# A change to a kernel

A Trainium2 kernel in Tile for eight cores. Each change is traced through the code before it is run; then its result is given, and at the end why.

## The inputs

From the reference program:

~~~python
D_MODEL = 1024
BATCH = 1
SEQ = 1024
DEPTH = 2
N_META = 16
CONV_CH = 512
CONV_K = 31
ATT_HEADS = 8
HEAD_DIM = 64
ATT_WIDTH = ATT_HEADS * HEAD_DIM
IDX_HEADS = 8
IDX_DIM = 64
TOPK_MAX = 256
Q_BLOCK = 128
ROPE_THETA = 10000.0
AB_SPLIT_WIDTHS = (CONV_CH, CONV_CH, ATT_WIDTH, ATT_WIDTH, ATT_WIDTH, IDX_HEADS * IDX_DIM, IDX_DIM, IDX_HEADS)
RNN_WIDTH = 1280
RNN_BLOCKS = 10
RNN_BLOCK_W = RNN_WIDTH // RNN_BLOCKS
RNN_CONV_K = 4
RG_C = 8.0
N_GROUPS = 4
EXPERTS_PER_GROUP = 8
N_EXPERTS = N_GROUPS * EXPERTS_PER_GROUP
TOP_K_INNER = 2
D_EXPERT = 512
EXPERT_BLOCK = 128
LN_EPS = 1e-5
DN_ALPHA = (2 * DEPTH) ** 0.25
DN_BETA = (8 * DEPTH) ** -0.25
N_EVEN = (DEPTH + 1) // 2
N_ODD = DEPTH // 2
kernel_name = 'hybrid_conv_dsa_rglru_hmoe'
~~~

The reference program's inputs, by name, type and shape, before any split over the cores:

~~~text
x: bfloat16 [1, 1024, 1024]
meta_tokens: bfloat16 [16, 1024]
ab_w_in: bfloat16 [1, 1024, 3144]
ab_conv_w: bfloat16 [1, 31, 512]
ab_conv_b: bfloat16 [1, 512]
ab_ln_g: bfloat16 [1, 512]
ab_ln_b: bfloat16 [1, 512]
ab_w_out: bfloat16 [1, 1024, 1024]
c_w_in: bfloat16 [1, 1024, 2560]
c_conv_w: bfloat16 [1, 4, 1280]
c_conv_b: bfloat16 [1, 1280]
c_gate_a_w: bfloat16 [1, 10, 128, 128]
c_gate_a_b: bfloat16 [1, 1280]
c_gate_x_w: bfloat16 [1, 10, 128, 128]
c_gate_x_b: bfloat16 [1, 1280]
c_lambda: bfloat16 [1, 1280]
c_w_out: bfloat16 [1, 1280, 1024]
moe_router_group_w: bfloat16 [2, 1024, 4]
moe_router_group_b: bfloat16 [2, 4]
moe_router_expert_w: bfloat16 [2, 1024, 32]
moe_router_expert_b: bfloat16 [2, 32]
moe_w_gate: bfloat16 [2, 32, 1024, 512]
moe_w_up: bfloat16 [2, 32, 1024, 512]
moe_w_down: bfloat16 [2, 32, 512, 1024]
ln_mix_g: bfloat16 [2, 1024]
ln_mix_b: bfloat16 [2, 1024]
ln_ffn_g: bfloat16 [2, 1024]
ln_ffn_b: bfloat16 [2, 1024]
~~~

## The kernel

This version passes the check below. Parts that the changes do not touch are left out, as marked.

~~~python
import numpy as np
import concourse.bass as bass
from concourse import mybir
from concourse.kernels.custom_comms.mesh import tile_mesh_allgather_device, tile_mesh_alltoall_device
BF = mybir.dt.bfloat16
F = mybir.dt.float32
I32 = mybir.dt.int32
ALU = mybir.AluOpType
ACT = mybir.ActivationFunctionType
AX = mybir.AxisListType
RG = [list(range(8))]
ALPHA = float(4.0 ** 0.25)
NEG = -1.0e30
ES = 12288
def input_shard_spec():
    return {"x": (None, ("core_a", "core_b", "hbm"), None)}
def _consts():
# ... lines 18 to 25 left out
    g = np.concatenate([ident, perm, U, ident * hi, ident * (np.float32(ALPHA) - hi)], axis=1).astype(ml_dtypes.bfloat16)
# ... lines 27 to 35 left out
    rows = []
    for r in range(8):
# ... lines 38 to 41 left out
        rows.append(np.concatenate([np.cos(ang), np.sin(ang) * sg, thr], axis=1))
    return np.ascontiguousarray(g), np.ascontiguousarray(small), np.ascontiguousarray(np.stack(rows), dtype=np.float32)
def kernel(tc, ins, outs):
    nc = tc.nc
    V, S, G, PE, SY = nc.vector, nc.scalar, nc.gpsimd, nc.tensor, nc.sync
# ... lines 47 to 53 left out
    with contextlib.ExitStack() as top:
        pp = top.enter_context(tc.sbuf_pool(name="persist", bufs=1))
        Wbig = pp.tile([128, 4 * ES], BF, name="Wbig")
        Wo = pp.tile([128, 10240], BF, name="Wo")
        cst = pp.tile([128, 640], BF, name="cst")
        identb, permb, Ub = cst[:, 0:128], cst[:, 128:256], cst[:, 256:384]
        aIs = (cst[:, 384:512], cst[:, 512:640])
        onesb = pp.tile([128, 128], BF, name="onesb")
        io16 = pp.tile([128, 640], mybir.dt.float16, name="io16")
        hds = [nc.dram_tensor("k_hd%d" % l, [1040, 1024], BF) for l in range(2)]
        yds = [[nc.dram_tensor("k_yd%d%d" % (l, c), [1040, 512], BF) for c in range(2)] for l in range(2)]
        small = pp.tile([128, 64], F, name="small")
        smallb = pp.tile([128, 32], BF, name="smallb")
        onec = pp.tile([128, 16], F, name="onec")
        eps = pp.tile([128, 1], F, name="eps")
        mhalf = pp.tile([128, 1], F, name="mhalf")
        V.memset(eps[:], 1e-5)
        V.memset(mhalf[:], -0.5)
        wr = pp.tile([128, 2, 8, 36], BF, name="wr")
        brw = pp.tile([128, 2, 36], BF, name="brw")
        pay = pp.tile([128, 1088], BF, name="pay")
        payM = pp.tile([16, 1088], BF, name="payM")
        hT = pp.tile([128, 8, 144], BF, name="hT")
        lg = pp.tile([128, 2, 1024], BF, name="lg")
        def load_w(dst, src):
            SY.dma_start(out=dst, in_=src)
        wq = Wbig[:, 2 * ES:4 * ES].rearrange("p (c k n) -> p c k n", c=6, k=8)
        w_in = ins["ab_w_in"][0].rearrange("(k p) n -> p k n", p=128)
        def expert_dma(l, j, parts=(0, 1, 2)):
            base = j * ES
# ... lines 84 to 89 stand in the diff
        def residual(ps, rows, res):
            for c in range(2):
                for i in range(2):
                    PE.matmul(ps[0:rows, c * 512:(c + 1) * 512], lhsT=aIs[i][0:rows, 0:rows], rhs=res[:, c * 512:(c + 1) * 512], start=(i == 0), stop=False)
        def ln_rows(wp, ps, hb, y=None):
            if y is None:
                y = wp.tile([128, 1024], F, name="y128")[:]
            bs = wp.tile([128, 2, 6], F, name="bs128")
            for i in range(2):
                V.bn_stats(bs[:, i], ps[:, i * 512:(i + 1) * 512])
            mv = wp.tile([128, 2], F, name="mv128")
            V.bn_aggr(mv[:], bs[:].rearrange("p a b -> p (a b)"))
            rsd = wp.tile([128, 1], F, name="rsd128")
            G.tensor_tensor(out=rsd[:], in0=mv[:, 1:2], in1=eps[:], op=ALU.add)
            G.tensor_tensor(out=rsd[:], in0=rsd[:], in1=mhalf[:], op=ALU.pow)
            V.scalar_tensor_tensor(out=y, in0=ps[:, 0:1024], scalar=mv[:, 0:1], in1=lg[:, 0], op0=ALU.subtract, op1=ALU.mult)
            for i in range(2):
                V.scalar_tensor_tensor(out=hb[:, i * 512:(i + 1) * 512], in0=y[:, i * 512:(i + 1) * 512], scalar=rsd[:], in1=lg[:, 1, i * 512:(i + 1) * 512], op0=ALU.mult, op1=ALU.add)
        def ln_meta(wp, ps, hb, y):
            q = wp.tile([16, 4], F, name="lnm")
            S.activation(out=y, in_=ps, func=ACT.Identity, accum_out=q[:, 0:1])
            G.tensor_scalar(out=q[:, 1:2], in0=q[:, 0:1], scalar1=-1.0 / 1024, scalar2=None, op0=ALU.mult)
            S.activation(out=hb, in_=y, func=ACT.Square, bias=q[:, 1:2], accum_out=q[:, 2:3])
# ... lines 113 to 115 left out
            S.activation(out=y, in_=y, func=ACT.Identity, scale=q[:, 2:3], bias=q[:, 3:4])
# ... lines 117 to 124 left out
        with contextlib.ExitStack() as st:
# ... lines 126 to 128 left out
            def sct():
                return psp.tile([128, 1024], F, name="sc")
            def mit():
                return psp.tile([128, 512], F, name="mi", bufs=3)
            MS = psp.tile([128, 512], F, name="ms", bufs=1)
            xo = m0.tile([128, 1024], BF, name="xo")
            xm = m0.tile([16, 1024], BF, name="xm")
# ... lines 136 to 139 left out
            SY.dma_start(out=xo[:], in_=ins["x"][0])
            SY.dma_start(out=wk[:, :, 64:136], in_=w_in[:, :, 3072:3144])
            S.dma_start(out=cst[:], in_=gtab[:, :])
            S.dma_start(out=xm[:], in_=ins["meta_tokens"][:, :])
            S.dma_start(out=rt[:], in_=rtab[bass.ds(pid, 1)].rearrange("o p n -> p (o n)"))
            S.dma_start(out=cwr[0:31, :], in_=ins["ab_conv_w"][0])
            for i, nm in enumerate(("ab_conv_b", "ab_ln_g", "ab_ln_b")):
                S.dma_start(out=cwr[31 + i:32 + i, :], in_=ins[nm][0:1, :])
# ... lines 148 to 150 left out
            io1152 = Wbig[:, 22224:24304].bitcast(F)
            G.iota(io1152, pattern=[[1, 1040]], base=0, channel_multiplier=0, allow_small_or_imprecise_dtypes=True)
            G.iota(io16[:], pattern=[[1, 640]], base=1, channel_multiplier=0, allow_small_or_imprecise_dtypes=True)
            cbias = m0.tile([128, 1040], BF, name="cbias")
            V.memset(onec[:], 1.0)
            V.memset(onesb[:], 1.0)
            KV = Wbig[:, 21072:22224]
            kTm = m0.tile([128, 5, 16], BF, name="kTm")
            vm = m0.tile([16, 512], BF, name="vm")
            qT = m0.tile([128, 4, 144], BF, name="qT")
            qiT = m0.tile([128, 4, 128], BF, name="qiT")
            wif = m0.tile([128, 8], F, name="wif")
            cw = m0.tile([128, 4, 204], BF, name="cw")
# ... lines 164 to 166 left out
            cat = m0.tile([128, 8, 144], BF, name="cat")
            xT = hT
            tp = mit()[:].bitcast(BF).rearrange("p (a b) -> p a b", a=8)
            for k in range(8):
                PE.transpose(tp[:, k], xo[:, k * 128:(k + 1) * 128], identb)
            V.tensor_copy(xT[:, :, 0:128], tp)
            tp = mit()[:].bitcast(BF).rearrange("p (a b) -> p a b", a=8)
            for k in range(8):
                PE.transpose(tp[:, k, 0:16], xm[:, k * 128:(k + 1) * 128], identb[0:16, 0:16])
# ... lines 176 to 178 left out
            DG = Wbig[:, 0:15872].rearrange("p (t k n) -> p t k n", t=4, k=31)
            cwt = mit()[:].bitcast(BF)
            for t in range(4):
                PE.transpose(cwt[:, t * 34:(t + 1) * 34], cwr[:, t * 128:(t + 1) * 128], identb[0:34, 0:34])
# ... lines 183 to 190 left out
            def diag_pool(t):
                G.tensor_tensor(out=DG[:, t], in0=identb.unsqueeze(1).to_broadcast([128, 31, 128]),
                                in1=cwb[:, t, 0:31].unsqueeze(2).to_broadcast([128, 31, 128]), op=ALU.mult)
            def diag_dve(t):
                for k in range(31):
                    V.tensor_scalar(out=DG[:, t, k], in0=identb, scalar1=cwh[:, t, k:k + 1], scalar2=None, op0=ALU.mult)
            diag_pool(2)
            diag_dve(0)
            T12 = m0.tile([128, 1152], F, name="T12")
            rope_n = [0]
            def rope(ps, n, table, adds):
# ... lines 202 to 208 left out
                t1 = T12[:, off:off + 288].rearrange("p (t n) -> p t n", t=2)
                t2 = T12[:, off + 288:off + 576].rearrange("p (t n) -> p t n", t=2)
                cosb = table[:, 0:144].unsqueeze(1).to_broadcast([128, n, 144])
                sinb = table[:, 144:288].unsqueeze(1).to_broadcast([128, n, 144])
# ... lines 213 to 219 left out
                        PE.matmul(ps[:, i * 144:(i + 1) * 144], lhsT=lhs_of(i, k), rhs=xT[:, k, :], start=(k == 0), stop=(k == 7))
            def wcol(c, half):
                return lambda i, k: wq[:, c, k, (half * 2 + i) * 128:(half * 2 + i + 1) * 128]
            ps = sct()
            proj(ps, lambda i, k: wk[:, k, 0:128], 1)
            rope(ps, 1, rt, [(V, KV[:, 512:640].unsqueeze(1), 0, 128), (V, kTm[:, 4:5, :], 128, 144)])
            for half in range(2):
                ps = sct()
                proj(ps, wcol(0, half), 2)
                rope(ps, 2, rt, [(V, KV[:, half * 256:(half + 1) * 256].rearrange("p (t n) -> p t n", t=2), 0, 128),
                                 (V, kTm[:, half * 2:half * 2 + 2, :], 128, 144)])
            pv = mit()
            for k in range(8):
                PE.matmul(pv[:], lhsT=xT[:, k, 0:128], rhs=wq[:, 1, k, :], start=(k == 0), stop=(k == 7))
            S.copy(KV[:, 640:1152], pv[:])
            tile_mesh_allgather_device(tc, KVa[:], KV, "R p f -> S p R f", replica_groups=RG)
            G.tensor_copy(wq[0:1, 5, 0, 0:1], KVa[0:1, 0, 0:1])
# ... lines 237 to 242 stand in the diff
                rope(ps, 2, rt, [(V, qiT[:, half * 2:half * 2 + 2, :], 0, 128)])
            pw = mit()
            for k in range(8):
                PE.matmul(pw[:, 0:8], lhsT=xT[:, k, 0:128], rhs=wk[:, k, 128:136], start=(k == 0), stop=(k == 7))
            V.tensor_scalar(out=wif[:], in0=pw[:, 0:8], scalar1=float(8 ** -0.5 * 64 ** -0.5), scalar2=None, op0=ALU.mult)
            for half in range(2):
                ps = sct()
                proj(ps, wcol(3, half), 2)
                rope(ps, 2, rtq, [(V, qT[:, half * 2:half * 2 + 2, :], 0, 144)])
            diag_pool(3)
            G.tensor_scalar(out=cbias[:], in0=io1152[:, 0:1040], scalar1=rt[:, 288:289], scalar2=NEG, op0=ALU.is_gt, op1=ALU.mult)
            G.memset(cbias[:, 1024:1040], 0.0)
            pv = mit()
            for k in range(8):
                PE.matmul(pv[0:16, :], lhsT=xT[:, k, 128:144], rhs=wq[:, 1, k, :], start=(k == 0), stop=(k == 7))
            S.copy(vm[:], pv[0:16, :])
            SY.dma_start(out=small[:], in_=stab[:, :])
            for l in range(2):
                S.dma_start(out=wr[:, l, :, 0:4], in_=ins["moe_router_group_w"][l].rearrange("(k p) n -> p k n", p=128))
                S.dma_start(out=wr[:, l, :, 4:36], in_=ins["moe_router_expert_w"][l].rearrange("(k p) n -> p k n", p=128))
                S.dma_start(out=brw[:, l, 0:4], in_=ins["moe_router_group_b"][l].partition_broadcast(128))
                S.dma_start(out=brw[:, l, 4:36], in_=ins["moe_router_expert_b"][l].partition_broadcast(128))
            G.tensor_copy(smallb[:], small[:, 0:32])
            acc = m0.tile([128, 1040], F, name="acc")
            pmi = (MS[:, 0:64], mit()[:, 0:64])
            for h in range(8):
                lo = 64 * (h % 2)
                PE.matmul(pmi[h % 2][:, (h // 2) * 16:(h // 2) * 16 + 16], lhsT=qiT[lo:lo + 64, h // 2, :], rhs=kTm[lo:lo + 64, 4, :], start=True, stop=True)
            rm = m0.tile([128, 8, 16], F, name="rm")
            for b in range(2):
                S.activation(out=rm[:, 4 * b:4 * b + 4], in_=pmi[b].rearrange("p (h k) -> p h k", h=4), func=ACT.Relu)
# ... lines 274 to 290 stand in the diff
                proj(pg, wcol(5, half), 2)
                sg = wp.tile([128, 2, 144], F, name="sg")
                S.activation(out=sg[:], in_=pg[:, 0:288].rearrange("p (t n) -> p t n", t=2), func=ACT.Tanh, scale=0.5)
                proj(pa, wcol(4, half), 2)
                p3 = pa[:, 0:288].rearrange("p (t n) -> p t n", t=2)
                for d0, s0, n in ((30, 0, 128), (188, 128, 16)):
                    V.scalar_tensor_tensor(out=cw[:, half * 2:half * 2 + 2, d0:d0 + n], in0=sg[:, :, s0:s0 + n], scalar=1.0, in1=p3[:, :, s0:s0 + n], op0=ALU.add, op1=ALU.mult)
            G.memset(cw[:, :, 158:188], 0.0)
            G.tensor_copy(ah[:], cw[:, :, 128:158])
            tile_mesh_allgather_device(tc, aha[:, 1:9, :], ah[:].rearrange("p t n -> p (t n)"), "R p f -> S p R f", replica_groups=RG)
            G.tensor_copy(aha[:, 0, :].rearrange("p (t n) -> p t n", t=4), cw[:, :, 174:204])
            G.tensor_copy(cw[:, :, 0:30], aha[:, bass.ds(pid, 1), :].rearrange("p o (t n) -> p (o t) n", t=4))
            G.tensor_copy(Wo[0:1, 0:1], cw[0:1, 0, 0:1])
            load_w(Wo[:, 0:8192].rearrange("p (k n) -> p k n", k=8), ins["ab_w_out"][0].rearrange("(k p) n -> p k n", p=128))
            load_ln("ln_mix_g", "ln_mix_b", 0)
            for j in (2, 3):
                hold(Wbig[0:1, j * ES:(j + 1) * ES].rearrange("p (a b) -> p a b", a=3)[:, :, 0:1], cw[0:1, 0, 0:3].unsqueeze(2))
                expert_dma(0, j)
            yc = m0.tile([128, 4, 174], F, name="yc")
            sq = m0.tile([128, 4, 174], F, name="sq")
            of = m0.tile([128, 128], F, name="of")
            G.memset(of[:], 1.0 / 512)
            pcs = []
            for i in range(2):
                pc = mit()
                pcs.append(pc)
                for t in (2 * i, 2 * i + 1):
# ... lines 318 to 330 stand in the diff
                pm = MS[:, 64:238]
                for t in range(4):
                    PE.matmul(pm, lhsT=of[:], rhs=yc[:, t], start=(t == 0), stop=(t == 3))
                mn = m0.tile([128, 174], F, name="mn")
                S.copy(mn[:], pm)
                G.tensor_tensor(out=yc[:], in0=yc[:], in1=mn[:].unsqueeze(1).to_broadcast([128, 4, 174]), op=ALU.subtract)
                G.tensor_tensor(out=sq[:], in0=yc[:], in1=yc[:], op=ALU.mult)
            def conv_out():
                pm2 = MS[:, 238:412]
                for t in range(4):
                    PE.matmul(pm2, lhsT=of[:], rhs=sq[:, t], start=(t == 0), stop=(t == 3))
                rs = m0.tile([128, 174], F, name="mn2")[:]
                S.activation(out=rs, in_=pm2, func=ACT.Identity, bias=eps[:])
                r0 = rt[:, 0:174]
# ... lines 345 to 351 stand in the diff
                    G.tensor_tensor(out=r0, in0=r0, in1=r1, op=ALU.mult)
                G.tensor_tensor(out=yc[:], in0=yc[:], in1=r0.unsqueeze(1).to_broadcast([128, 4, 174]), op=ALU.mult)
                for t in range(4):
                    G.tensor_scalar(out=yc[:, t], in0=yc[:, t], scalar1=cvf[:, t, 1:2], scalar2=cvf[:, t, 2:3], op0=ALU.mult, op1=ALU.add)
            def conv_silu():
                S.activation(out=sq[:], in_=yc[:], func=ACT.Tanh)
                G.tensor_tensor(out=sq[:], in0=sq[:], in1=yc[:], op=ALU.mult)
                for d0, s0, n in ((0, 0, 128), (128, 158, 16)):
                    G.tensor_tensor(out=cat[:, 0:4, d0:d0 + n], in0=sq[:, :, s0:s0 + n], in1=yc[:, :, s0:s0 + n], op=ALU.add)
            mskb = m0.tile([128, 1040], BF, name="mskb")
            lo_t = m0.tile([128, 1], F, name="lo_t")
            rng = m0.tile([128, 1], F, name="rng")
            Rt = m0.tile([128, 16], F, name="Rt")
            mid = m0.tile([128, 1], F, name="mid")
            mm = m0.tile([128, 1], F, name="mm")
# ... lines 367 to 378 stand in the diff
                last = it == NIT - 1
                S.activation(out=junk2, in_=acc[:, 0:512], func=ACT.Sign, scale=-1.0, bias=mid[:], accum_out=scn[:])
                V.tensor_scalar(out=junk, in0=acc[:, 512:1040], scalar1=mid[:], scalar2=0.0, op0=ALU.is_ge, op1=ALU.add, accum_out=cnt[:])
                if 9 <= it <= 12:
                    conv_evict(it - 9)
                elif it == 13:
                    conv_mean()
                V.tensor_tensor(out=mm[:], in0=mid[:], in1=Rt[:, it:it + 1] if last else Rt[:, it + 1:it + 2], op=ALU.subtract)
                V.scalar_tensor_tensor(out=flg[:], in0=cnt[:], scalar=2.0, in1=scn[:], op0=ALU.mult, op1=ALU.is_ge)
                V.scalar_tensor_tensor(out=mid[:], in0=flg[:], scalar=Rt[:, it:it + 1], in1=mm[:], op0=ALU.mult, op1=ALU.add)
                if it == NIT - 5:
                    G.tensor_copy(cbias[:, 0:1], mid[:])
                    wu = mit()
                    for _ in range(12):
                        PE.matmul(wu[:], lhsT=identb, rhs=cbias[:, 0:512], start=True, stop=True)
            V.tensor_scalar(out=mskb[:], in0=acc[:], scalar1=mid[:], scalar2=NEG, op0=ALU.is_lt, op1=ALU.mult)
            expert_dma(0, 1)
            def meta_queries():
                pms = sct()
# ... lines 398 to 402 left out
                for b in range(2):
                    V.tensor_tensor(out=sm8[:, b * 4:b * 4 + 4], in0=pms[0:16, b * 512:b * 512 + 64].rearrange("p (h k) -> p h k", h=4),
                                    in1=small[0:16, 32:48].unsqueeze(1).to_broadcast([16, 4, 16]), op=ALU.add)
                mx8 = m0.tile([16, 8], F, name="mx8")
                V.tensor_reduce(out=mx8[:], in_=sm8[:], axis=AX.X, op=ALU.max)
                V.tensor_tensor(out=sm8[:], in0=sm8[:], in1=mx8[:].unsqueeze(2).to_broadcast([16, 8, 16]), op=ALU.subtract)
                pm8 = m0.tile([16, 8, 16], BF, name="pm8")
                S.activation(out=pm8[:], in_=sm8[:], func=ACT.Exp)
                yield
                V.tensor_reduce(out=mx8[:], in_=pm8[:], axis=AX.X, op=ALU.add)
                V.reciprocal(mx8[:], mx8[:])
                tpb = mit()[:].bitcast(BF)
                for h in range(8):
                    PE.transpose(tpb[0:16, h * 16:(h + 1) * 16], pm8[:, h, :], identb[0:16, 0:16])
# ... lines 417 to 419 left out
                pms = mit()
                for h in range(8):
                    PE.matmul(pms[0:16, h * 64:(h + 1) * 64], lhsT=pmT[:, (h % 2) * 4 + h // 2, :], rhs=vm[:, h * 64:(h + 1) * 64], start=True, stop=True)
                yield
                om = m0.tile([16, 512], BF, name="om")
                for b in range(2):
                    V.tensor_tensor(out=om[:].rearrange("p (t b d) -> p b t d", b=2, d=64)[:, b], in0=pms[0:16, 0:512].rearrange("p (t b d) -> p b t d", b=2, d=64)[:, b],
                                    in1=mx8[:, b * 4:b * 4 + 4].unsqueeze(2).to_broadcast([16, 4, 64]), op=ALU.mult)
                tpa = mit()[:].bitcast(BF)
                for j in range(4):
                    PE.transpose(tpa[:, j * 16:(j + 1) * 16], om[:, j * 128:(j + 1) * 128], identb[0:16, 0:16])
                yield
                V.tensor_copy(cat[:, 4:8, 128:144], tpa[:, 0:64].rearrange("p (t n) -> p t n", t=4))
            oown = m0.tile([128, 512], BF, name="oown")
            pmt, pmo = MS[:, 412:476], mit()[:, 0:64]
            for h in range(8):
                lo = 64 * (h % 2)
                o = (h // 2) * 16
                PE.matmul((pmt, pmo)[h % 2][:, o:o + 16], lhsT=qT[lo:lo + 64, h // 2, 0:128], rhs=kTm[lo:lo + 64, h // 2, :], start=True, stop=True)
            mneg = m0.tile([128, 8, 16], F, name="mneg")
            mmin = m0.tile([128, 8], F, name="mmin")
            for b in range(2):
                V.scalar_tensor_tensor(out=mneg[:, 4 * b:4 * b + 4], in0=(pmt, pmo)[b].rearrange("p (h k) -> p h k", h=4), scalar=-1.0,
                                       in1=mskb[:, 1024:1040].unsqueeze(1).to_broadcast([128, 4, 16]), op0=ALU.mult, op1=ALU.subtract)
            V.tensor_reduce(out=mmin[:], in_=mneg[:], axis=AX.X, op=ALU.min)
            nmx = m0.tile([128, 8], F, name="nmx")
            sm = m0.tile([128, 8], F, name="sm")
            pso = mit()
            def qk(h):
                lo = 64 * (h % 2)
                ps = sct()
# ... lines 451 to 463 stand in the diff
                tpa = mit()[:].bitcast(BF).rearrange("p (a b) -> p a b", a=8)
                for j in range(8):
                    PE.transpose(tpa[:, j], pb[:, j * 128:(j + 1) * 128], identb)
                tpb = MS[:, (h % 2) * 64:64 + (h % 2) * 64].bitcast(BF)
                PE.transpose(tpb[0:16, :], pb[:, 1024:1040], identb)
                V.tensor_copy(pT[:, 0:5], tpa[:, 0:5])
                S.copy(pT[:, 5:8], tpa[:, 5:8])
                S.copy(pT[0:16, 8], tpb[0:16, :])
                return pT
            def pv(h, pT):
# ... lines 474 to 480 stand in the diff
            for h in range(8):
                pb = smax(h, cur[h % 2])
                if h < 6:
                    cur[h % 2] = qk(h + 2)
                pT = transpose_p(h, pb)
# ... lines 486 to 514 stand in the diff
            if srcO is not None:
                tp = psp.tile([128, 8, 128], BF, name="tph")
                for k in range(8):
                    PE.transpose(tp[:, k], srcO[:, k * 128:(k + 1) * 128], identb)
                V.tensor_copy(hT[:, 0:4, 0:128], tp[:, 0:4])
                V.tensor_copy(hT[:, 4:8, 0:128], tp[:, 4:8])
            if srcM is not None:
                tp = psp.tile([128, 8, 128], BF, name="tph")
                for k in range(8):
                    PE.transpose(tp[:, k, 0:16], srcM[:, k * 128:(k + 1) * 128], identb[0:16, 0:16])
                V.tensor_copy(hT[:, :, 128:144], tp[:, :, 0:16])
        def route(wp, psp, l, rows, c0, Gout):
            n = "%d" % rows
            pl = psp.tile([128, 36], F, name="pl")
            for k in range(8):
                PE.matmul(pl[0:rows, :], lhsT=hT[:, k, c0:c0 + rows], rhs=wr[:, l, k, :], start=(k == 0), stop=(k == 7))
            L = wp.tile([rows, 36], F, name="L" + n)
            V.tensor_tensor(out=L[:], in0=pl[0:rows, :], in1=brw[0:rows, l], op=ALU.add)
            mx = wp.tile([rows, 1], F, name="mx" + n)
            V.tensor_reduce(out=mx[:], in_=L[:, 0:4], axis=AX.X, op=ALU.max)
            tg = wp.tile([rows, 4], F, name="tg" + n)
            V.tensor_scalar(out=tg[:], in0=L[:, 0:4], scalar1=mx[:], scalar2=None, op0=ALU.subtract)
            eg = wp.tile([rows, 4], F, name="eg" + n)
            gp = wp.tile([rows, 1], F, name="gp" + n)
            S.activation(out=eg[:], in_=tg[:], func=ACT.Exp, accum_out=gp[:])
            tg2 = wp.tile([rows, 4], F, name="tg2" + n)
            V.tensor_scalar(out=tg2[:], in0=tg[:], scalar1=0.0, scalar2=NEG, op0=ALU.is_lt, op1=ALU.mult)
            el = wp.tile([rows, 4, 8], F, name="el" + n)
            V.tensor_tensor(out=el[:], in0=L[:, 4:36].rearrange("p (a b) -> p a b", a=4), in1=tg2[:].unsqueeze(2).to_broadcast([rows, 4, 8]), op=ALU.add)
            m8 = wp.tile([rows, 8], F, name="m8" + n)
            elf = el[:].rearrange("p a b -> p (a b)")
            V.max(m8[:], elf)
            dd = wp.tile([rows, 1], F, name="dd" + n)
            V.tensor_tensor(out=dd[:], in0=m8[:, 0:1], in1=m8[:, 1:2], op=ALU.subtract)
            gg = wp.tile([rows, 3], F, name="gg" + n)
            S.activation(out=gg[:, 0:1], in_=dd[:], func=ACT.Tanh, scale=0.5)
            V.reciprocal(gp[:], gp[:])
# ... lines 552 to 554 left out
            t1 = wp.tile([rows, 32], F, name="rt1" + n)
            t2 = wp.tile([rows, 32], F, name="rt2" + n)
# ... lines 557 to 566 left out
        def moe(l, nxt):
# ... lines 568 to 571 left out
            yd = yds[l]
            with contextlib.ExitStack() as st:
# ... lines 574 to 589 left out
                G.tensor_copy(aux[:, :, 0:1], smallb[:, 12:13].unsqueeze(1).to_broadcast([128, 9, 1]))
                G.tensor_copy(aux[:, :, 1:2], smallb[:, 16:25].unsqueeze(2))
                if meta:
                    G.memset(Gall[:, 8, :], 0.0)
                with tc.psum_pool(name="r%d" % l, bufs=1) as psp:
# ... lines 595 to 598 left out
                    if meta:
                        with tc.issue_after(gi.ins):
                            lnm_end()
                            SY.dma_start(out=hd[1024:1040, :], in_=payM[:, 0:1024])
# ... lines 603 to 605 left out
                    V.tensor_copy(Gb[:, 0:nt].unsqueeze(3), Gall[:, 0:nt].rearrange("p t (j c) -> p t j c", c=8)[:, :, :, bass.ds(pid, 1)])
# ... lines 607 to 613 left out
                    with nc.allow_low_precision("gate parts: one of four is nonzero"):
                        V.tensor_reduce(out=aux[:, 0:nt, 2:4], in_=Gb[:, 0:nt].rearrange("p t (h e) -> p t h e", h=2), axis=AX.X, op=ALU.add)
# ... lines 616 to 618 left out
                    V.tensor_tensor(out=c8[:], in0=pos[:, :, nt:nt + 1].to_broadcast([128, 4, 8]),
                                    in1=small[:, 0:8].unsqueeze(1).to_broadcast([128, 4, 8]), op=ALU.is_gt)
                    ext = wp.tile([128, 4], F, name="ext")
                    V.tensor_reduce(out=ext[:], in_=c8[:], axis=AX.X, op=ALU.add)
# ... lines 623 to 630 left out
                    def extra_sel(wx):
# ... lines 632 to 640 left out
                        V.tensor_tensor(out=px[:, :, 0:nt], in0=pos[:, :, 0:nt], in1=off[:].unsqueeze(2).to_broadcast([128, 4, nt]), op=ALU.subtract)
# ... lines 642 to 644 left out
                        V.tensor_tensor(out=qx[:, :, 0:nt], in0=qx[:, :, 0:nt], in1=ind[:].unsqueeze(2).to_broadcast([128, 4, nt]), op=ALU.mult)
                        exf = wx.tile([128, 1], F, name="exf")
                        V.tensor_tensor(out=i1[:], in0=ind[:], in1=small[:, 8:12], op=ALU.mult)
                        V.tensor_reduce(out=exf[:], in_=i1[:], axis=AX.X, op=ALU.add)
# ... lines 649 to 656 left out
                    V.tensor_tensor(out=sb_[:, :, 0:nt], in0=pos[:, :, 0:nt], in1=small[:, 26:30].unsqueeze(2).to_broadcast([128, 4, nt]), op=ALU.add)
# ... lines 658 to 660 left out
                    V.tensor_reduce(out=sid[:, 0:nt], in_=sa[:, :, 0:nt].rearrange("p e t -> p t e"), axis=AX.X, op=ALU.add)
# ... lines 662 to 680 left out
                    PE.matmul(pt[:].rearrange("p a b -> p (a b)"), lhsT=identb, rhs=z25[:], start=True, stop=False)
# ... lines 682 to 685 left out
                    for _ in range(8):
                        PE.matmul(wu[:], lhsT=identb, rhs=OH[:, 0, 0:512], start=True, stop=True)
                    ti, gate, si = slots(wp, pt, 5, "")
                def gather(dst, ti, b):
                    G.indirect_dma_start(out=dst, out_offset=None, in_=hd[:, :], in_offset=bass.IndirectOffsetOnAxis(ap=ti[:, b:b + 1].bitcast(mybir.dt.uint32), axis=0))
                sc_last = [None, None]
                def scatter(src, si, b, c, rare=False):
                    ins_ = G.indirect_dma_start(out=yd[c][:, :], out_offset=bass.IndirectOffsetOnAxis(ap=si[:, b:b + 1].bitcast(mybir.dt.uint32), axis=0), in_=src, in_offset=None,
                                         bounds_check=1039, oob_is_err=False).ins
# ... lines 695 to 698 left out
                def transp(psp, src, dst):
                    tp = psp.tile([128, 8, 128], BF, name="tpx")
                    for k in range(8):
                        PE.transpose(tp[:, k], src[:, k * 128:(k + 1) * 128], identb)
                    V.tensor_copy(dst[:, 0:4], tp[:, 0:4])
                    S.copy(dst[:, 4:8], tp[:, 4:8])
                def ffn_in(psp, xt, ebase, o, nm):
                    ps = psp.tile([128, 4, 128], F, name=nm)
                    for f in range(4):
                        for k in range(8):
                            PE.matmul(ps[:, f], lhsT=Wbig[:, bass.ds(ebase + o + k * 512 + f * 128, 128)], rhs=xt[:, k], start=(k == 0), stop=(k == 7))
# ... lines 710 to 717 left out
                def ffn_out(psp, hb, ebase, gcol, yout, c):
                    py = psp.tile([128, 512], F, name="py")
                    for i in range(4):
                        PE.matmul(py[:], lhsT=hb[:, i], rhs=Wbig[:, bass.ds(ebase + 8192 + i * 1024 + c * 512, 512)], start=(i == 0), stop=(i == 3))
                    S.activation(out=yout[:, c * 512:c * 512 + 256], in_=py[:, 0:256], func=ACT.Copy, scale=gcol)
# ... lines 723 to 727 left out
                with tc.If(nreg > 1):
                    with tc.For_i(1, nreg) as _i:
                        with tc.sbuf_pool(name="lw%d" % l, bufs=1) as wx, tc.psum_pool(name="lp%d" % l, bufs=1) as psp:
# ... lines 731 to 734 left out
                            V.tensor_reduce(out=sid2[:, 0:nt], in_=px2[:, :, 0:nt].rearrange("p e t -> p t e"), axis=AX.X, op=ALU.add)
# ... lines 736 to 776 left out
                with tc.sbuf_pool(name="l%d" % l, bufs=1) as wx, tc.psum_pool(name="lnp%d" % l, bufs=1) as psp:
# ... lines 778 to 782 left out
                    po = psp.tile([128, 1024], F, name="po")
                    residual(po, 128, pay[:, 0:1024])
                    if meta:
                        pom = psp.tile([128, 1024], F, name="pom")
                        residual(pom, 16, payM[:, 0:1024])
                    wu = psp.tile([128, 512], F, name="wu2")
                    for _ in range(8):
                        PE.matmul(wu[:], lhsT=identb, rhs=pay[:, 0:512], start=True, stop=True)
                    for c in range(2):
                        for r in range(8):
                            PE.matmul(po[:, c * 512:(c + 1) * 512], lhsT=identb, rhs=RC[c][:, r], start=False, stop=(r == 7))
                    ln_rows(wx, po, pay[:, 0:1024])
                    if meta:
                        for c in range(2):
                            for r in range(8):
                                PE.matmul(pom[0:16, c * 512:(c + 1) * 512], lhsT=identb[0:16, 0:16], rhs=RM[c][:, r], start=False, stop=(r == 7))
                        ym = wx.tile([16, 1024], F, name="y16")
                        ln_meta(wx, pom[0:16, :], payM[:, 0:1024], ym[:])()
        wcin = ins["c_w_in"][0].rearrange("(k p) n -> p k n", p=128)
        cv = [Wbig[:, o:o + 4096].rearrange("p (k n) -> p k n", k=8) for o in (3 * ES + 4096, 2 * ES + 8192, 2 * ES, 2 * ES + 4096, 3 * ES)]
# ... lines 803 to 813 left out
        def prep1():
            SY.dma_start(out=cvr[1:5, :], in_=ins["c_conv_w"][0])
            for i, nm in ((0, "c_gate_x_b"), (5, "c_lambda"), (32, "c_conv_b"), (64, "c_gate_a_b")):
                SY.dma_start(out=cvr[i:i + 1, :], in_=ins[nm][0:1, :])
            G.memset(onr[:], 1.0)
            G.memset(qrt[:], 0.25)
            with tc.psum_pool(name="pr1", bufs=1) as psp:
                tp = psp.tile([128, 10, 8], BF, name="tpc")
                for n in range(10):
                    PE.transpose(tp[:, n, 0:6], cvr[0:6, n * 128:(n + 1) * 128], identb[0:6, 0:6])
                V.tensor_copy(cvf[:], tp[:, :, 0:6])
            lam = cvf[:, :, 5]
            S.activation(out=hla[:], in_=lam, func=ACT.Abs)
            S.activation(out=hla[:], in_=hla[:], func=ACT.Exp, scale=-1.0)
            S.activation(out=hla[:], in_=hla[:], func=ACT.Ln, bias=onec[:, 0:1])
            V.tensor_scalar(out=lb[:], in0=lam, scalar1=-1.0, scalar2=0.0, op0=ALU.mult, op1=ALU.max)
            V.tensor_tensor(out=hla[:], in0=hla[:], in1=lb[:], op=ALU.add)
            V.tensor_scalar(out=hla[:], in0=hla[:], scalar1=-4.0, scalar2=None, op0=ALU.mult)
        def load_c(cs):
            for c in cs:
                load_w(cv[c], wcin[:, :, c * 512:(c + 1) * 512])
        def after0(stage, t):
# ... lines 836 to 841 stand in the diff
                load_c((2, 3, 4))
            elif stage == "sums":
                for c in range(2):
                    hold(cv[c][0:1, 0, 0:1], t[0:1, 0, 0:1])
                load_c((0, 1))
            if stage.startswith("block"):
                i = int(stage[5:])
                with tc.issue_after(t.ins):
                    for n in (2 * i, 2 * i + 1):
                        for k in range(4):
                            V.tensor_scalar(out=d1[:, n, k], in0=identb, scalar1=cvf[:, n, k + 1:k + 2], scalar2=None, op0=ALU.mult)
        moe(0, after0)
        def expert_held(j, parts, src):
            base = j * ES
            for i in parts:
                hold(Wbig[0:1, base + i * 4096:base + i * 4096 + 1], src)
            expert_dma(1, j, parts)
        with contextlib.ExitStack() as st:
            m1 = st.enter_context(tc.sbuf_pool(name="m1", bufs=1))
            NX = 147
# ... lines 862 to 870 left out
                    ps = psp.tile([128, 3, 144], F, name="ps")
# ... lines 872 to 888 left out
            hold(Wo[0:1, 0:1], xr[0:1, 0, 0:1])
            load_w(Wo[:].rearrange("p (k n) -> p k n", k=10), ins["c_w_out"][0].rearrange("(k p) n -> p k n", p=128))
# ... lines 891 to 900 left out
            with tc.psum_pool(name="q2", bufs=2) as psp, tc.sbuf_pool(name="q2s", bufs=2) as wp:
                for n0, n1 in ((0, 3), (3, 6), (6, 8), (8, 10)):
# ... lines 903 to 905 left out
                    pi = psp.tile([128, 3, NX], F, name="pi")
# ... lines 907 to 911 left out
                    for i, ps in ((0, pr), (1, pi)):
# ... lines 913 to 915 left out
                    S.activation(out=tr[:, n0:n1], in_=pr[:, 0:m], func=ACT.Tanh, scale=0.5)
                    ti = wp.tile([128, 3, NX], F, name="ti")
                    S.activation(out=ti[:, 0:m], in_=pi[:, 0:m], func=ACT.Tanh, scale=0.5)
                    for n in range(n0, n1):
                        S.activation(out=av[:, n], in_=tr[:, n], func=ACT.Exp, scale=hla[:, n:n + 1], bias=hla[:, n:n + 1])
                    V.scalar_tensor_tensor(out=uv[:, n0:n1], in0=ti[:, 0:m], scalar=1.0, in1=xc[:, n0:n1], op0=ALU.add, op1=ALU.mult)
                    G.tensor_tensor(out=sq[:, n0:n1], in0=av[:, n0:n1], in1=av[:, n0:n1], op=ALU.mult)
                sm = m1.tile([128, 10], F, name="sm")
                V.tensor_reduce(out=sm[:], in_=tr[:, :, 0:128], axis=AX.X, op=ALU.add)
                V.scalar_tensor_tensor(out=sm[:], in0=sm[:], scalar=128.0, in1=hla[:], op0=ALU.add, op1=ALU.mult)
                S.activation(out=ce[:, 0], in_=sm[:], func=ACT.Exp)
                S.activation(out=sq[:], in_=sq[:], func=ACT.Sqrt, scale=-0.25, bias=qrt[:])
                V.tensor_copy(a0[:].unsqueeze(2), av[:, :, 0:1])
# ... lines 929 to 932 left out
                V.tensor_copy(ce[:, 1].unsqueeze(2), hs[:, :, 127:128])
# ... lines 934 to 944 left out
                V.tensor_tensor(out=a0[:].unsqueeze(2), in0=a0[:].unsqueeze(2), in1=cc_[:, :, bass.ds(pid, 1)], op=ALU.mult)
                V.tensor_tensor(out=uv[:, :, 0:1], in0=uv[:, :, 0:1], in1=a0[:].unsqueeze(2), op=ALU.add)
# ... lines 947 to 953 left out
            wov = Wo[:].rearrange("p (k n) -> p k n", k=10)
            with tc.psum_pool(name="wop1", bufs=1) as psp:
                po = psp.tile([128, 1024], F, name="po")
                residual(po, 128, pay[:, 0:1024])
                for k in range(10):
                    for c in range(2):
                        PE.matmul(po[:, c * 512:(c + 1) * 512], lhsT=yT[:, k], rhs=wov[:, k, c * 512:(c + 1) * 512], start=False, stop=(k == 9))
                ln_rows(m1, po, pay[:, 0:1024])
# ... lines 962 to 965 left out
        with tc.sbuf_pool(name="fin", bufs=1) as wp:
# ... lines 967 to 972 left out
            for c in range(2):
                (SY, S)[c].dma_start(out=outs[0][0].rearrange("(r p) f -> p r f", p=128)[:, :, c * 512:(c + 1) * 512], in_=FIN[c][:])
~~~

## The check

Each version is built for the chip and then run in the instruction-level simulator with its race detector on. The run must end, and the outputs must be finite and agree with the reference within bounds. A version can fail by a data race, a semaphore race, a deadlock, NaN or inf, wrong values, a read of memory that it has not written, or a refusal by the build. The simulator fills memory that was never written with NaN and refuses most reads of bytes that still belong to an earlier tile. Tile gives a tile its slot at its first write; tiles of one tag take their slots in the order in which the code first writes them, while other ready work may be reordered; a deadlock over slots is found when the kernel is built.

## Change 1, to the kernel above

~~~diff
--- before.py
+++ after.py
@@ -84,6 +84,11 @@
             for i in parts:
                 load_w(Wbig[:, base + i * 4096: base + (i + 1) * 4096].rearrange("p (k n) -> p k n", k=(8, 8, 4)[i]),
                        ins[("moe_w_gate", "moe_w_up", "moe_w_down")[i]][l, bass.ds(pid + 8 * j, 1)].rearrange("o (k p) n -> p (o k) n", p=128))
+        zr = pp.tile([128, 512], BF, name="zr")
+        G.memset(zr[:], 0.0)
+        def zero_rows(l, c):
+            SY.dma_start(out=yds[l][c][0:1024, :].rearrange("(s p) f -> p s f", p=128), in_=zr[:].unsqueeze(1).to_broadcast([128, 8, 512]))
+            SY.dma_start(out=yds[l][c][1024:1040, :], in_=zr[0:16, :])
         def load_ln(gn, bn, l):
             SY.dma_start(out=lg[:, 0], in_=ins[gn][l].partition_broadcast(128))
             SY.dma_start(out=lg[:, 1], in_=ins[bn][l].partition_broadcast(128))
@@ -237,6 +242,7 @@
             G.tensor_copy(wq[0:1, 4, 0, 0:1], KVa[0:1, 0, 0:1])
             for c in (5, 4):
                 load_w(wq[:, c], w_in[:, :, offs[c]:offs[c] + 512])
+            zero_rows(0, 0)
             for half in range(2):
                 ps = sct()
                 proj(ps, wcol(2, half), 2)
@@ -274,17 +280,21 @@
             G.tensor_tensor(out=rm[:].rearrange("p (b t) k -> p t b k", b=2), in0=rm[:].rearrange("p (b t) k -> p t b k", b=2),
                             in1=wif[:].rearrange("p (t b) -> p t b", b=2).unsqueeze(3).to_broadcast([128, 4, 2, 16]), op=ALU.mult)
             V.tensor_reduce(out=acc[:, 1024:1040], in_=rm[:].rearrange("p h k -> p k h"), axis=AX.X, op=ALU.add)
+            accB = T12[:, 0:1040]
+            G.memset(accB[:, 1024:1040], 0.0)
             for h in range(8):
                 lo = 64 * (h % 2)
                 ps = sct()
                 for c in range(2):
                     PE.matmul(ps[:, c * 512:(c + 1) * 512], lhsT=qiT[lo:lo + 64, h // 2, :], rhs=KVa[lo:lo + 64, c * 4:(c + 1) * 4, 512:640], start=True, stop=True)
-                r = Wbig[:, 15872 + (h % 2) * 2080:17920 + (h % 2) * 2080].bitcast(F)
+                ro = (15872, 17920, 24576, 26624)[h % 4]
+                r = Wbig[:, ro:ro + 2048].bitcast(F)
                 S.activation(out=r, in_=ps[:], func=ACT.Relu)
-                if h == 0:
-                    V.tensor_scalar(out=acc[:, 0:1024], in0=r, scalar1=wif[:, 0:1], scalar2=None, op0=ALU.mult)
+                E, ac = (G, accB) if h % 3 == 0 else (V, acc)
+                if h < 2:
+                    E.tensor_scalar(out=ac[:, 0:1024], in0=r, scalar1=wif[:, h:h + 1], scalar2=None, op0=ALU.mult)
                 else:
-                    V.scalar_tensor_tensor(out=acc[:, 0:1024], in0=r, scalar=wif[:, h:h + 1], in1=acc[:, 0:1024], op0=ALU.mult, op1=ALU.add)
+                    E.scalar_tensor_tensor(out=ac[:, 0:1024], in0=r, scalar=wif[:, h:h + 1], in1=ac[:, 0:1024], op0=ALU.mult, op1=ALU.add)
             diag_dve(1)
             for half in range(2):
                 pg, pa = mit(), mit()
@@ -318,13 +328,7 @@
                     for k in range(31):
                         PE.matmul(pc[:, (t % 2) * 174:(t % 2 + 1) * 174], lhsT=DG[:, t, k], rhs=cw[:, t, k:k + 174], start=(k == 0), stop=(k == 30))
             expert_dma(0, 0)
-            zr = Wo[:, 8192:9216]
-            G.memset(zr, 0.0)
-            G.tensor_scalar(out=zr[0:16, :], in0=cw[0:16].rearrange("p t n -> p (t n)")[:, 0:1].to_broadcast([16, 1024]), scalar1=0.0, scalar2=None, op0=ALU.mult)
-            for l in range(2):
-                for c in range(2):
-                    SY.dma_start(out=yds[l][c][0:1024, :].rearrange("(s p) f -> p s f", p=128), in_=zr[:, 0:512].unsqueeze(1).to_broadcast([128, 8, 512]))
-                    SY.dma_start(out=yds[l][c][1024:1040, :], in_=zr[0:16, 0:512])
+            zero_rows(0, 1)
             def conv_evict(t):
                 S.activation(out=yc[:, t], in_=pcs[t // 2][:, (t % 2) * 174:(t % 2 + 1) * 174], func=ACT.Identity, bias=cvf[:, t, 0:1])
             def conv_mean():
@@ -345,7 +349,7 @@
                 r1 = rtq[:, 0:174]
                 V.tensor_scalar(out=r1.bitcast(I32), in0=rs.bitcast(I32), scalar1=1, scalar2=None, op0=ALU.logical_shift_right)
                 V.tensor_scalar(out=r0.bitcast(I32), in0=r1.bitcast(I32), scalar1=-1, scalar2=0x5f3759df, op0=ALU.mult, op1=ALU.add)
-                for _ in range(3):
+                for _ in range(2):
                     G.tensor_tensor(out=r1, in0=r0, in1=r0, op=ALU.mult)
                     G.tensor_tensor(out=r1, in0=r1, in1=rs, op=ALU.mult)
                     G.tensor_scalar(out=r1, in0=r1, scalar1=-0.5, scalar2=1.5, op0=ALU.mult, op1=ALU.add)
@@ -367,12 +371,11 @@
             cnt = m0.tile([128, 1], F, name="cnt")
             scn = m0.tile([128, 1], F, name="scn")
             flg = m0.tile([128, 1], F, name="flg")
-            V.tensor_reduce(out=lo_t[:], in_=acc[:], axis=AX.X, op=ALU.min)
-            V.tensor_reduce(out=rng[:], in_=acc[:], axis=AX.X, op=ALU.max)
+            V.tensor_tensor_reduce(out=acc[:], in0=acc[:], in1=accB, scale=1.0, scalar=3.0e38, op0=ALU.add, op1=ALU.min, accum_out=lo_t[:])
+            V.tensor_tensor_reduce(out=acc[:], in0=acc[:], in1=cbias[:], scale=1.0, scalar=-3.0e38, op0=ALU.add, op1=ALU.max, accum_out=rng[:])
             V.tensor_tensor(out=rng[:], in0=rng[:], in1=lo_t[:], op=ALU.subtract)
             V.tensor_scalar(out=Rt[:], in0=small[:, 48:64], scalar1=rng[:], scalar2=None, op0=ALU.mult)
             V.tensor_tensor(out=mid[:], in0=lo_t[:], in1=Rt[:, 0:1], op=ALU.add)
-            V.tensor_tensor(out=acc[:], in0=acc[:], in1=cbias[:], op=ALU.add)
             junk = Wbig[:, 20032:20560]
             junk2 = Wbig[:, 20560:21072]
             for it in range(NIT):
@@ -451,13 +454,22 @@
                 for c in range(2):
                     PE.matmul(ps[:, c * 512:(c + 1) * 512], lhsT=qT[lo:lo + 64, h // 2, 0:128], rhs=KVa[lo:lo + 64, c * 4:(c + 1) * 4, (h // 2) * 128:(h // 2 + 1) * 128], start=True, stop=True)
                 return ps
+            pinst = [None, None]
+            def finish(g):
+                V.reciprocal(sm[:, g * 4:g * 4 + 4], sm[:, g * 4:g * 4 + 4])
+                V.tensor_tensor(out=oown[:, g * 256:(g + 1) * 256].rearrange("p (h d) -> p h d", h=4), in0=pso[:, g * 256:(g + 1) * 256].rearrange("p (h d) -> p h d", h=4),
+                                in1=sm[:, g * 4:g * 4 + 4].unsqueeze(2).to_broadcast([128, 4, 64]), op=ALU.mult)
+                tpa = mit()[:].bitcast(BF).rearrange("p (a b) -> p a b", a=8)
+                for j in range(2):
+                    PE.transpose(tpa[:, j], oown[:, (g * 2 + j) * 128:(g * 2 + j + 1) * 128], identb)
+                V.tensor_copy(cat[:, 4 + g * 2:6 + g * 2, 0:128], tpa[:, 0:2])
             def smax(h, ps):
                 nm = (acc, T12)[h % 2]
                 hh = h // 2 + 4 * (h % 2)
-                G.tensor_copy(nm[:, 1024:1040], mneg[:, hh])
+                V.tensor_copy(nm[:, 1024:1040], mneg[:, hh])
                 V.tensor_tensor_reduce(out=nm[:, 0:1024], in0=ps[:], in1=mskb[:, 0:1024], scale=-1.0, scalar=mmin[:, hh:hh + 1], op0=ALU.add, op1=ALU.min, accum_out=nmx[:, h:h + 1])
                 pb = wp.tile([128, 1040], BF, name="pb")
-                S.activation(out=pb[:], in_=nm[:, 0:1040], func=ACT.Exp, scale=-1.0, bias=nmx[:, h:h + 1], accum_out=sm[:, h:h + 1])
+                pinst[0] = S.activation(out=pb[:], in_=nm[:, 0:1040], func=ACT.Exp, scale=-1.0, bias=nmx[:, h:h + 1], accum_out=sm[:, h:h + 1])
                 return pb
             def transpose_p(h, pb):
                 pT = wp.tile([128, 9, 128], BF, name="pT")
@@ -474,7 +486,7 @@
                 po = pso[:, h * 64:(h + 1) * 64]
                 for j in range(8):
                     PE.matmul(po, lhsT=pT[:, j], rhs=KVa[:, j, 640 + h * 64:640 + (h + 1) * 64], start=(j == 0), stop=False)
-                PE.matmul(po, lhsT=pT[0:16, 8], rhs=vm[:, h * 64:(h + 1) * 64], start=False, stop=True)
+                pinst[1] = PE.matmul(po, lhsT=pT[0:16, 8], rhs=vm[:, h * 64:(h + 1) * 64], start=False, stop=True)
             mqs = meta_queries()
             cur = [qk(0), qk(1)]
             prev = None
@@ -486,29 +498,30 @@
                 if prev is not None:
                     pv(h - 1, prev)
                 prev = pT
-                if h == 1:
+                if h == 0:
                     conv_out()
+                if h == 4:
+                    with tc.issue_after(pinst[0].ins):
+                        conv_silu()
+                if h == 5:
+                    finish(0)
                 next(mqs, None)
-            conv_silu()
             pv(7, prev)
-            V.reciprocal(sm[:], sm[:])
-            V.tensor_tensor(out=oown[:].rearrange("p (h d) -> p h d", h=8), in0=pso[:].rearrange("p (h d) -> p h d", h=8), in1=sm[:].unsqueeze(2).to_broadcast([128, 8, 64]), op=ALU.mult)
-            tpa = mit()[:].bitcast(BF).rearrange("p (a b) -> p a b", a=8)
-            for j in range(4):
-                PE.transpose(tpa[:, j], oown[:, j * 128:(j + 1) * 128], identb)
-            V.tensor_copy(cat[:, 4:8, 0:128], tpa[:, 0:4])
             wov = Wo[:, 0:8192].rearrange("p (k n) -> p k n", k=8)
-            po, pom = sct(), sct()
-            residual(po, 128, xo[:])
-            residual(pom, 16, xm[:])
-            def wout(ps, rows, c0, k0):
+            def wout(ps, rows, c0, k0, k1):
                 for c in range(2):
-                    for k in range(k0, k0 + 4):
-                        PE.matmul(ps[0:rows, c * 512:(c + 1) * 512], lhsT=cat[:, k, c0:c0 + rows], rhs=wov[:, k, c * 512:(c + 1) * 512], start=False, stop=(k == 7))
-            wout(pom, 16, 128, 0)
-            wout(pom, 16, 128, 4)
-            wout(po, 128, 0, 0)
-            wout(po, 128, 0, 4)
+                    for k in range(k0, k1):
+                        i = PE.matmul(ps[0:rows, c * 512:(c + 1) * 512], lhsT=cat[:, k, c0:c0 + rows], rhs=wov[:, k, c * 512:(c + 1) * 512], start=False, stop=(k == 7))
+                return i
+            with tc.issue_after(pinst[1].ins):
+                po, pom = sct(), sct()
+                residual(po, 128, xo[:])
+                wout(po, 128, 0, 0, 6)
+                finish(1)
+                pi = wout(po, 128, 0, 6, 8)
+            with tc.issue_after(pi.ins):
+                residual(pom, 16, xm[:])
+                wout(pom, 16, 128, 0, 8)
             ln_rows(m0, po, pay[:, 0:1024], acc[:, 0:1024])
             lnm_end = ln_meta(m0, pom[0:16, 0:1024], payM[:, 0:1024], Wo[0:16, 8192:10240].bitcast(F))
         def make_hT(psp, srcO, srcM):
@@ -836,6 +849,8 @@
             if stage == "slots":
                 prep1()
             elif stage == "block0":
+                for c in range(2):
+                    zero_rows(1, c)
                 SY.dma_start(out=wg2[:, 0], in_=ins["c_gate_a_w"][0].rearrange("n c d -> c n d"))
                 SY.dma_start(out=wg2[:, 1], in_=ins["c_gate_x_w"][0].rearrange("n c d -> c n d"))
             elif stage == "block2":
~~~

### Trace

1. Hunks, in order.
 - `zr` becomes a persistent [128,512] bf16 tile, zeroed by G, with a helper `zero_rows(l, c)` that issues two SY DMAs into `yds[l][c]`.
 - `zero_rows(0, 0)` is issued after the loads of `wq` slots 5 and 4.
 - The index-score loop uses four `r` areas, and splits work between V on `acc` and G on `accB = T12[:, 0:1040]`.
 - The old `Wo` zero block goes; `zero_rows(0, 1)` stands there.
 - Newton steps go from 3 to 2.
 - Two `tensor_tensor_reduce` calls replace two reduces and one add.
 - `finish(g)`, `pinst` and a V copy in `smax` appear.
 - The end of attention is re-ordered with `issue_after`: `conv_out` at h=0, `conv_silu` at h=4, `finish(0)` at h=5, `wout` with k0 and k1.
 - `zero_rows(1, c)` is issued at stage "block0".

2. Zero rows: are all rows zeroed, and from written bytes? `G.memset(zr[:], 0.0)` writes every element before any DMA in code. Rows 0:1024 are 8 × 128 and rows 1024:1040 are 16, so 1040 are covered. Pairs (0,0), (0,1), (1,0) and (1,1) each occur once. The source repeats through a broadcast; destination elements are each named once, which is the form the Trainium skill's DMA page allows.

3. Is each zero write ahead of its scatter? (0,0) and (0,1) are coded before `moe(0, after0)`. (1,c) is coded inside layer 0, and only `moe(1)` scatters into `yds[1]`. Lines 695 to 698, in `scatter`, are left out. The printed order is zero first, into the same DRAM tensor objects, so the write-after-write is visible to dependency tracking. The stage "block0" already issued SY loads, so the new DMAs sit in a branch that runs.

4. Space: `zr` adds 1 KiB per partition. Several pools are in left-out lines, so no total can be formed. The old `zr` in `Wo[:, 8192:9216]` is gone; the `ln_meta` scratch there, `Wo[0:16, 8192:10240]`, is first written by the Identity activation.

5. Score areas: `ro` is 15872, 17920, 24576, 26624, each 2048 bf16 = 1024 fp32. The first two end at 19968, below `junk` at 20032 and above `DG`, which ends at 15872. The last two cover 24576 to 28672, which is exactly `wq` slot 0 (8 × 512 = 4096 from 2·ES). Is slot 0 still needed? Its reader is `wcol(0, half)`, the key projection, coded much earlier. Printed later reads use slots 1, 2, 3, 4 and 5. Expert 2 lands there through `hold` and `expert_dma(0, j)` for j=2, coded after the loop, so those writes wait for the readers of `r`. Four areas by h%4 give: h=0 area 0, h=4 area 0 again, h=7 area 3; Relu at h=4 waits for G's read at h=0.

6. Accumulators by hand.
 - h=0: G, `accB` by tensor_scalar.
 - h=1: V, `acc` by tensor_scalar.
 - h=2: V adds; h=3: G adds; h=4 and 5: V; h=6: G; h=7: V.
 Each accumulator's first use is an overwrite because both h=0 and h=1 satisfy `h < 2`. Columns 1024:1040 of `acc` come from the meta reduce, and those of `accB` from the memset. All 1040 columns of both are written.

7. Is `T12` free? Rope's last printed use is the `qT` projection, coded before. The next use is `smax` for odd h, after the reduce that reads `accB`. Both conflicts are on one tile and are ordered.

8. Is `E.scalar_tensor_tensor` legal on G? Operands `r`, `wif` and `accB` are all SBUF, so the PSUM ban does not apply. Every partition start is 0, and each Q7 core reads only its own 16 partitions, so the warning on consecutive Pool instructions does not bite. The Trainium skill does not say whether Pool offers this fused form; every other printed use is on V, and `conv_silu` spends two G instructions where one fused would do. This stays an open build risk.

9. Threshold search. The first reduce gives `acc += accB` with min into `lo_t` (start 3.0e38, below fp32's maximum). The second adds `cbias` and takes the max into `rng`. The min is therefore still over unmasked scores; had it come after `cbias` it would be -1e30. The max is now over visible scores only, which is non-empty because columns 1024:1040 of `cbias` are 0. The k-th largest visible score lies in the range. Rt and `mid` follow in order. Summation order changes only rounding.

10. Newton with two steps from the magic start: the relative error goes about 3.4e-2, 1.8e-3, 5e-6. This is far under bf16 rounding of `cat`.

11. `smax`: the V copy of `mneg` into `nm[:, 1024:1040]` reads SBUF fp32 and follows in code the Exp that read the same `nm` two heads earlier. It closes as an ordinary tracked overwrite.

12. `finish(0)` at h=5: `pv(4)` was just coded, so heads 0 to 3 (pso columns 0:256) are complete. Head 4's `start=True` cleared only written bits in the bank, and data stays readable, as the Trainium skill's PSUM page states. Can V's read collide with `pv(5)` in the same bank? That is one tile and two engines, so the bank tracking serialises it. `sm[:, 0:4]` holds heads 0 to 3 and its reciprocal is taken once; `finish(1)` takes 4:8. `cat` blocks 4:6 and 6:8 match oown blocks 0,1 and 2,3.

13. Slots of "mi" (3): `pso` holds one from `pv(0)` to `finish(1)`. A meta tile may be live across a yield, which leaves one. At h=5, transpose_p's `tpa` is freed by V and S copies already coded, then finish's `tpa` takes that slot, and its reader needs only its own transposes. The meta tile's reader does not depend on `finish`. No cycle. `finish(1)` comes after the loop with no live meta tile visible.

14. `conv_out` at h=0: `pm2` is MS 238:412, apart from `tpb` at 0:64 and 64:128. Could a transpose into MS between pm2's four matmuls clear its bits? They are consecutive on PE and share the bank of one tile, with queue order between them, so the group is intact. `conv_mean` wrote `sq` at it=13, earlier.

15. `conv_silu` under `issue_after(pinst[0].ins)`: the edge binds only S's Tanh behind Exp of head 4. Tanh waits for `yc` from G, whose chain comes from `conv_out` at h=0; that chain needs nothing from after head 4. No loop forms.

16. Tail: `pinst[1]` is the last matmul of `pv(7)`. `po` gets the residual (start on each bank), then k=0..5 for c=0 and 1; cat 0:4 comes from `conv_silu` and 4:6 from `finish(0)`. Then come `finish(1)` and k=6,7 with stop at k=7. The transposes between go to a "mi" bank, so po's bits survive. `pom` follows `pi`; cat columns 128:144 come from `conv_silu` and the meta generator, which is advanced eight times as before. "sc" order is po then pom, both after the qk tiles are read. No backward edge is found.

17. Weighing: no race, hang, stale read or wrong index is found. The riskiest new accesses are the two `r` areas over `wq` slot 0, closed by `ro = (15872, 17920, 24576, 26624)[h % 4]` against the earlier `proj(ps, wcol(0, half), 2)` and the later `hold`. What remains is the fused instruction on Pool and 1 KiB of space, both build matters without printed evidence against them. The forecast is a pass, with a refusal by the build as the chief alternative.

Verdict before the run: it passes the check (chance of passing: 71 in 100).

### Result

The version was refused by the build.

~~~text
ValueError: I-482: Engine Pool is invalid for TensorScalarPtr instruction. Must be DVE. A scalar_tensor_tensor runs only on the Vector engine (DVE), and the compiler refuses the program. Use nc.vector.scalar_tensor_tensor
~~~

## Trying a fix

Step 8 left this risk open: I-482 refuses Pool for `E.scalar_tensor_tensor`, and `h % 3 == 0` makes E `G` there at heads 3 and 6. A repair that keeps these heads on `G` needs Pool's own multiply and add; both forms are printed on `G`. No other printed `G` line uses the fused form.

~~~diff
--- before.py
+++ after.py
@@ -294,6 +294,9 @@
                 if h < 2:
                     E.tensor_scalar(out=ac[:, 0:1024], in0=r, scalar1=wif[:, h:h + 1], scalar2=None, op0=ALU.mult)
+                elif h % 3 == 0:
+                    G.tensor_scalar(out=r, in0=r, scalar1=wif[:, h:h + 1], scalar2=None, op0=ALU.mult)
+                    G.tensor_tensor(out=accB[:, 0:1024], in0=accB[:, 0:1024], in1=r, op=ALU.add)
                 else:
-                    E.scalar_tensor_tensor(out=ac[:, 0:1024], in0=r, scalar=wif[:, h:h + 1], in1=ac[:, 0:1024], op0=ALU.mult, op1=ALU.add)
+                    V.scalar_tensor_tensor(out=acc[:, 0:1024], in0=r, scalar=wif[:, h:h + 1], in1=acc[:, 0:1024], op0=ALU.mult, op1=ALU.add)
             diag_dve(1)
             for half in range(2):
~~~

Heads 3 and 6 now scale `r` in place and add it to `accB`, both on Pool in SBUF, each core on its own partitions. No tile is added. The later Relu or `hold` on an area waits for the add through tracking. The sum differs only by rounding. The untested remainder is what the refusal hid: the space of `zr`, the float seeds of the two reduces, and the edges of `issue_after`. Chance of passing: 77 in 100.

The patched version passed the check.

The run confirms that this refusal is gone and that the whole patched version passes the check; it was not run on a chip. The patch cures the fault for the check and keeps heads 0, 3 and 6 on `G`. It gives up the fused form for heads 3 and 6, each now two Pool instructions, of which the first also overwrites `r`. No other printed line needs this repair.

## Why change 1 failed

A `scalar_tensor_tensor` is an instruction of the Vector engine alone; the rule comes from the build's own message. Before the change the score loop called it as `V.scalar_tensor_tensor` for heads 1 to 7, so the operation always had the engine that it needs. Choosing the engine through `E` removed that, while `tensor_scalar` with a per-partition scalar stays legal on `G`, as the `cbias` line shows.

On a chip. The build refuses this version, so no program exists and nothing reaches a chip.

The trace in hindsight. Step 8 asked the right question, whether `E.scalar_tensor_tensor` is legal on G, but it tested only the memory of the operands and the Q7 partitions, and left the operation itself as "an open build risk". Step 17 then set that risk aside as lacking printed evidence against it and forecast a pass.

The evidence was in step 8 itself: every other printed `scalar_tensor_tensor` is called on V, and `conv_silu` spells its multiply and add out on G. An operation new to an engine should have weighed as the leading fault. The passing run of the patched version bears this out: only those two heads' instructions had to change.

Step 8 also miscounts `conv_silu`: its add stands in a loop over two column ranges, so it spends three G instructions where one fused instruction per range, two in all, would do.

To carry over. When a change sends an existing operation to another engine through a variable such as `E`, list each operation and engine pair that the loop produces and check that the engine has that operation, besides checking its operands' memory. A fused form that the code calls on one engine only, and spells out in separate instructions on the other, is a strong sign that the second engine lacks it.
